# A change to a kernel

A Trainium2 kernel in raw Bass. Each change is traced through the code before it is run; then its result is given, and at the end why.

## The inputs

From the reference program:

~~~python
D_MODEL = 1024
BATCH = 1
SEQ = 256
DEPTH = 1
HEAD_DIM = 64
N_HEADS_MOBA = 8
N_HEADS_FOX = 8
MOBA_WIDTH = N_HEADS_MOBA * HEAD_DIM
FOX_WIDTH = N_HEADS_FOX * HEAD_DIM
MIX_WIDTH = MOBA_WIDTH + FOX_WIDTH
IN_WIDTH = 3 * MOBA_WIDTH + 3 * FOX_WIDTH + N_HEADS_FOX
MOBA_BLOCK = 256
MOBA_TOPK = 3
MOBA_QCHUNK = 64
FOX_QBLOCK = 128
N_BUCKETS = 32
MAX_DISTANCE = 128
N_MEM = 256
XATTN_HEADS = 4
XATTN_HEAD_DIM = D_MODEL // XATTN_HEADS
PEER_HEADS = 8
PEER_NKEYS = 128
PEER_N_EXPERTS = PEER_NKEYS * PEER_NKEYS
PEER_TOPK = 16
PEER_DKEY = 128
PEER_TOKEN_CHUNK = 128
EPS = 1e-6
NEG_INF = -1e30
kernel_name = "hymba_moba_fox_peer_layer"
_drawn_inputs = setup_inputs
def setup_inputs(seed: int = 0) -> dict:
    key = jax.random.key(seed)
    ks = jax.random.split(key, 24)
    nrm = lambda k, shape, s: jax.random.normal(k, shape, jnp.float32) * s
    gain = lambda k, shape: 1.0 + 0.01 * jax.random.normal(k, shape, jnp.float32)
    L = DEPTH
    return {
        "x": nrm(ks[0], (BATCH, SEQ, D_MODEL), 1.0),
        "mem": nrm(ks[1], (BATCH, N_MEM, D_MODEL), 1.0),
        "norm_mix": gain(ks[2], (L, D_MODEL)),
        "w_in": nrm(ks[3], (L, D_MODEL, IN_WIDTH), D_MODEL ** -0.5),
        "b_forget": 2.0 + 0.1 * jax.random.normal(ks[4], (L, N_HEADS_FOX), jnp.float32),
        "rel_bias": nrm(ks[5], (N_BUCKETS, N_HEADS_MOBA), 0.5),
        "g_moba_out": gain(ks[6], (L, MOBA_WIDTH)),
        "g_fox_out": gain(ks[7], (L, FOX_WIDTH)),
        "w_out": nrm(ks[8], (L, MIX_WIDTH, D_MODEL), MIX_WIDTH ** -0.5),
        "norm_xattn": gain(ks[9], (L, D_MODEL)),
        "norm_mem": gain(ks[10], (L, D_MODEL)),
        "w_xq": nrm(ks[11], (L, D_MODEL, D_MODEL), D_MODEL ** -0.5),
        "w_xk": nrm(ks[12], (L, D_MODEL, D_MODEL), D_MODEL ** -0.5),
        "w_xv": nrm(ks[13], (L, D_MODEL, D_MODEL), D_MODEL ** -0.5),
        "w_xo": nrm(ks[14], (L, D_MODEL, D_MODEL), D_MODEL ** -0.5),
        "norm_ffn": gain(ks[15], (L, D_MODEL)),
        "w_peer_query": nrm(ks[16], (L, D_MODEL, PEER_HEADS * PEER_DKEY), D_MODEL ** -0.5),
        "peer_subkeys_1": nrm(ks[17], (L, PEER_HEADS, PEER_NKEYS, PEER_DKEY // 2), (PEER_DKEY // 2) ** -0.5),
        "peer_subkeys_2": nrm(ks[18], (L, PEER_HEADS, PEER_NKEYS, PEER_DKEY // 2), (PEER_DKEY // 2) ** -0.5),
        "peer_expert_down": nrm(ks[19], (L, PEER_N_EXPERTS, D_MODEL), D_MODEL ** -0.5),
        "peer_expert_up": nrm(ks[20], (L, PEER_N_EXPERTS, D_MODEL), PEER_HEADS ** -0.5),
        "norm_final": gain(ks[21], (D_MODEL,)),
    }
def setup_inputs(seed=0):
    import zlib
    import numpy as np
    out = dict(_drawn_inputs(seed))
    spreads = {}
    factors = {'norm_mix': 3.129,
     'g_moba_out': 5.164,
     'g_fox_out': 5.415,
     'norm_xattn': 8.0,
     'norm_mem': 8.0,
     'norm_ffn': 35.944,
     'norm_final': 30.019}
    for name, (base, spread) in spreads.items():
        noise = np.random.default_rng([zlib.crc32(name.encode()), seed]).standard_normal(out[name].shape)
        drawn = base * np.exp(spread * noise) if base else spread * noise
        out[name] = __import__('jax').numpy.asarray(drawn.astype(out[name].dtype))
    for name, factor in factors.items():
        out[name] = (out[name] * factor).astype(out[name].dtype)
    return out
~~~

## The kernel

This version passes the check below. Parts that the changes do not touch are left out, as marked.

~~~python
import math
from contextlib import ExitStack
import numpy as np
import concourse.bass as bass
from concourse import mybir
P = 128
D = 1024
SEQ = 256
T = SEQ // P
M = 256
KC = D // P
HD = 64
NH = 8
BLK = 512
XH_N, XHD = 4, 256
PH, PK = 8, 16
NKEY = 128
N_BUCKETS, MAX_DISTANCE = 32, 128
EPS = 1e-6
NEG = -1e30
W_SLOTS = 6
MEM_SLOT = 5
HC = BLK // 2
NS = 6
NB = 2
RINGS = ((0, 6), (48, 8), (80, 10), (100, 12))
RING = RINGS[-1][1]
SIDE_END = 148
LAG = 4
SPT = PH * PK
FDIST = 384
# ... lines 32 to 45 left out
def hybrid_layer(nc, A, out, bias_scratch):
    f32, i32, u32, f32r = mybir.dt.float32, mybir.dt.int32, mybir.dt.uint32, mybir.dt.float32r
    ALU, ACT, AX = mybir.AluOpType, mybir.ActivationFunctionType, mybir.AxisListType
    expert_rows = A["expert_rows"]
    blocks = []
    for name, cols in (("w_in", 6), ("w_xk", 2), ("w_xv", 2), ("w_out", 2), ("w_xq", 2), ("w_xo", 2)):
        blocks += [(name, b) for b in range(cols)]
    SLOT = dict(zip(blocks, (0, 1, 2, 3, 4, 0, 1, 2, 3, 4, 0, 1, 2, 3, 4, MEM_SLOT)))
    NTH = {key: [k for k in blocks if SLOT[k] == SLOT[key]].index(key) + 1 for key in blocks}
    BEFORE = {key: [k for k in blocks if SLOT[k] == SLOT[key]][NTH[key] - 2] for key in blocks if NTH[key] > 1}
    halves = [(name, b, i) for name, b in blocks if name in ("w_xk", "w_xv", "w_in") for i in range(2)]
    HN = {key: q for q, key in enumerate(halves)}
    def half_job(q):
        name, b, i = halves[q]
        return {"w_xk": ("mK", b, i), "w_xv": ("mV", b, i), "w_in": ("winv" if i == 0 else "wina", b, i)}[name]
    def HN_of(st):
        return HN[({"mK": "w_xk", "mV": "w_xv"}[st[0]], st[1], st[2])]
    def quarters(name, t, i):
        return [(name, t, i, part) for part in range(4)]
    def high(q):
        return [("high", q, 0)] if q < len(halves) else []
    def low(q):
        return [("low", q, 0)] if q < len(halves) else []
    def head(t, h):
        return ([("PT", t, h)], [("S", t, h + 2)] if h + 2 < 2 * NH else [], [("O", t, h - 1)] if h else [])
    def whole_head(t, h):
        return sum(head(t, h), [])
    W_HALVES = 12
# ... lines 74 to 99 left out
    wout, xq = [quarters("wout", 0, b) for b in range(2)], [quarters("xq", 0, b) for b in range(2)]
    last = quarters(*half_job(len(halves) - 1))
# ... lines 102 to 105 left out
    for part in range(4):
# ... lines 107 to 114 left out
    main += [("o_out", 1, 0), ("o_root", 1, 0), ("o_out", 1, 1), ("o_root", 1, 1), ("o_scale", 1, 0), ("o_scale", 1, 1)]
    rest = [quarters("wout", 1, b) for b in range(2)]
    main += [("xo", 0, 0), ("oT", 1, 0), ("oT", 1, 1), ("xo", 0, 1), ("pT", 0, 0), ("y_start", 0, 0), ("square_p", 0, 0),
             ("pT", 0, 1), ("start", 0, 0), ("wq_first", 0, 0), ("sc_first", 0, 0), ("sc_first", 0, 1),
             ("y_start", 0, 1), ("root_p", 0, 0), ("top", 0, 0)]
    main += rest[1] + rest[0]
    slots = [((0, 0, 1, 2), ("wq", 0, 0)), (3, ("sc", 0, 0)), (3, ("sc", 0, 1)), ((11, 14, 16, 18), ("wq", 0, 1)), (12, ("root_x", 1, 0)),
             (13, ("xT", 1, 0)), (13, ("xT", 1, 1)), (16, ("rstd_x", 1, 0)), (23, ("sc", 0, 2)), (24, ("sc", 0, 3)),
             ((28, 31, 33, 36), ("xq", 1, 0)), ((38, 41, 43, 46), ("xq", 1, 1))]
    for h in range(XH_N):
# ... lines 125 to 128 left out
              (97, ("root_p", 1, 0)), (100, ("rstd_p", 1, 0)), ((101, 103, 105, 107), ("wq", 1, 0)),
              (111, ("sc", 1, 0)), (112, ("sc", 1, 1)), ((130, 132, 135, 137), ("wq", 1, 1)),
              (141, ("sc", 1, 2)), (142, ("sc", 1, 3))]
    HURRIED = (("wq", 0, 0), ("sc", 0, 0), ("sc", 0, 1))
    OWN = ("root_x", "rstd_x", "xnorm", "square_p", "root_p", "rstd_p")
    def after_slot(n, products):
        own = []
        for i, (at, st) in enumerate(slots):
            if products and isinstance(at, tuple):
                own += [(i, st + (part,)) for part, when in enumerate(at) if when == n]
            elif products:
                own += [(i, st + (None,))] if at == n else []
            else:
                last = at[-1] if isinstance(at, tuple) else at
                own += [(i, st)] if (last if st[0] in OWN else last + (1 if st in HURRIED else LAG)) == n else []
        own.sort(key=lambda e: (e[1][0] in ("xPT",), e[0]))
        return [st for _, st in own]
    def buffer(n):
        since, size = [r for r in RINGS if r[0] <= n][-1]
        return (n - since) % size
    def users(n):
        return [m for m in range(n) if buffer(m) == buffer(n)]
    FREED_BY = {2: ("wout", 1, 1), 4: ("wout", 1, 0), 6: ("xq", 1, 1), 8: ("xO", 1, XH_N - 1), 10: ("xo", 1, 1)}
    def block_heads(t, b):
        return range(1 if t == 0 and b == 0 else 4 * b, 4 * b + 4)
    TOP = ("keys", "key places", "keys out", "more keys", "more key places", "candidates", "sums", "sum places",
           "sums out", "more sums", "more sum places", "pairs", "ones", "picks", "experts", "gates")
    CHOICE = ("pairs", "ones", "picks", "experts")
    FIRST_TOP = TOP[:8] + tuple("first " + part for part in CHOICE) + TOP[8:11] + tuple(
        "last " + part for part in CHOICE) + TOP[15:]
    top_at = {}
    for H in range(1, T * PH):
        for j, part in enumerate(TOP):
            if H in (1, PH):
                n = (5 if H == 1 else SPT - 11) + j // 2
            elif H in (2, 4, PH + 1, PH + 2):
                n = {2: 13, 4: 41, PH + 1: SPT - 3, PH + 2: SPT + 9}[H] + 3 * j // 4
            else:
                n = (H - 1) * PK - (7 if H < 4 else 10) + j
            top_at.setdefault(n, []).append((part, H))
    def whole(steps, part):
        return [st[:3] for st in steps if len(st) == 3 or st[3] in (None, part)]
# ... lines 171 to 174 left out
    v_jobs = [st for st in ordered if st not in m_jobs and
              st[0] in ("gains", "memT", "hT", "forget", "skT", "winv", "S", "oT", "wout", "xT", "xO", "xo")]
    a_jobs = [st for st in ordered if st not in m_jobs and
              st[0] in ("bias", "wina", "PT", "xS", "xPT", "xq", "pT", "wq", "sc", "wq_first", "sc_first")]
    MN = {key: n for n, key in enumerate(m_jobs)}
    VN = {key: n for n, key in enumerate(v_jobs)}
    AN = {key: n for n, key in enumerate(a_jobs)}
    ctx = ExitStack()
    with ctx:
        def sb(name, shape, dt=f32):
            return ctx.enter_context(nc.sbuf_tensor(name, shape, dt))
        def pb(name, shape, dt=f32):
            return ctx.enter_context(nc.psum_tensor(name, shape, dt))
        def sem(name):
            return ctx.enter_context(nc.semaphore(name))
        first = ExitStack()
        with first:
            W_r, SPARE_r, QKVB_r, XH_r, SG_r, diag_r = [
                first.enter_context(nc.sbuf_tensor(name + "_r", shape, f32r))
                for name, shape in (("weights", [P, W_SLOTS, KC * BLK]), ("spare", [P, 4, D]), ("qkvb", [P, 8, D]),
                                    ("x_and_h", [P, T, 2, D]), ("scaled_gffn", [P, 2, D]), ("diag", [P, NS, P]))]
        W = sb("weights", [P, W_SLOTS, KC * BLK])
        SPARE = sb("spare", [P, 4, D])
        QKVB = sb("qkvb", [P, 8, D])
        XH = sb("x_and_h", [P, T, 2, D])
        SG = sb("scaled_gffn", [P, 2, D])
        diag = sb("diag", [P, NS, P])
        Q = QKVB[:, 0:2, :].rearrange("p t (c x) -> p t c x", c=KC)
        K = QKVB[:, 2:4, :].rearrange("p t (c x) -> p t c x", c=KC)
        V = QKVB[:, 4:6, :]
        B = QKVB[:, 6:8, :].rearrange("p a (h x) -> p (a h) x", h=4)
        X = [XH[:, t, 0, :] for t in range(T)]
        HTpage = [XH[:, t, 1, :] for t in range(T)]
        HT = [h.rearrange("p (c x) -> p c x", c=KC) for h in HTpage]
        KM = sb("mem_k", [P, KC, M])
        VM = sb("mem_v", [P, 2, D])
        XS = SG[:, 0, :]
        XQ = XS[:, :].rearrange("p (c x) -> p c x", c=KC)
        gffn = SG[:, 1, :]
        ident = sb("ident", [P, P])
        FM = sb("fox_mask", [P, SEQ])
        Ssb = sb("s_sb", [P, 2, SEQ])
        both = sb("probs_and_t", [P, 4, SEQ])
        Pr, PT = both[:, 0:2, :], both[:, 2:4, :]
        XPr = sb("x_probs", [P, 2, M])
        XPT = sb("x_probs_t", [P, 2, M])
        skT = sb("subkeys_t", [P, PH, NKEY])
# ... lines 222 to 238 left out
        kv = sb("key_vals", [P, 2, PK])
        ku = sb("key_idx", [P, 2, PK], u32)
        kf = sb("key_idx_f", [P, 2, PK])
        tv = sb("top_vals", [P, PK])
        pos = sb("top_pos", [P, PK], u32)
        pab = sb("pos_ab", [P, 2, PK], u32)
        pabf = sb("pos_ab_f", [P, 2, PK])
        hot = sb("one_hot", [P, 2, PK, PK])
        iota16 = sb("iota16", [P, PK])
        picked = sb("picked", [P, 2, PK])
        tneg = sb("top_neg", [P, 1])
        texp = sb("top_exp", [P, PK])
        tsum = sb("top_sum", [P, 1])
        tinv = sb("top_inv", [P, 1])
        IDX = sb("expert_idx", [P, 3, PK], i32)
        GATE = sb("gates", [P, 3, PK])
# ... lines 255 to 259 left out
        cand = Ssb[:, 0, :]
        sc = Ssb[:, 1, :].rearrange("p (a x) -> p a x", a=2)
        ROWS = [QKVB[:, 2 * i:2 * i + 2, :].rearrange("p a x -> p (a x)") for i in range(NB)]
# ... lines 263 to 266 left out
        def wslot(name, b):
            return SLOT[(name, b)]
        def wblk(name, b):
            return W[:, wslot(name, b), :].rearrange("p (k c) -> p k c", k=KC)
        SALL = [XH[:, 0, :, :].rearrange("p a x -> p (a x)"), W[:, wslot("w_xq", 1), 0:2 * D]]
        QR = [XS[:, :].rearrange("p (h x) -> p h x", h=PH),
# ... lines 273 to 277 left out
        YS = X
# ... lines 279 to 285 left out
        def half_block(q, of):
            wname, b, half = halves[q]
            return of[:, wslot(wname, b), :].rearrange("p (k c) -> p k c", k=KC)[:, :, half * HC:(half + 1) * HC]
# ... lines 289 to 294 left out
        YP = [y, v_pair]
        HP = [hp, a_pair]
        v_full, v_free = sem("v_full"), sem("v_free")
        a_full, a_free = sem("a_full"), sem("a_free")
# ... lines 299 to 318 left out
        top_in, top_exp, idx_ready, gate_ready = sem("top_in"), sem("top_e"), sem("idx_ready"), sem("gate_ready")
# ... lines 320 to 323 left out
        w_done, hp_ready, top_ch = sem("w_done"), sem("hp_ready"), sem("top_ch")
        out_ready, out_done = sem("out_ready"), sem("out_done")
        def bank_of(key):
            if key in MN:
                return mb[MN[key] % 2]
            return vb[VN[key] % 2] if key in VN else ab[AN[key] % 2]
        def full(key):
            if key in MN:
                return m_full, MN[key] + 1
            return (v_full, VN[key] + 1) if key in VN else (a_full, AN[key] + 1)
        def freed(key):
            if key in MN:
                by_vector = key[0] == "wout"
                return (m_added if by_vector else m_free,
                        len([k for k in m_jobs[:MN[key] + 1] if (k[0] == "wout") == by_vector]))
            return (v_free, VN[key] + 1) if key in VN else (a_free, AN[key] + 1)
        roots = [st for st in ordered if st[0] in ("root_m", "root_h", "o_root", "root_x", "root_p")]
        roots += [("root_y", 0, 0), ("root_y", 1, 0)]
        BY_STEPS = [st for st in roots if st[1] == 1 and st[0] in ("root_x", "root_p")] + [("root_y", 0, 0)]
        SUMS = {key: n + 1 for n, key in enumerate(roots)}
        SQ = {key: n + 1 for n, key in enumerate(st for st in roots if st not in BY_STEPS)}
        scales = [st for st in whole(main, 3) + [st for _, st in slots]
                  if st[0] in ("scale_m", "scale_h", "o_scale")]
        XN = {key: n + 1 for n, key in enumerate(scales)}
        SN = {key[1:]: n for n, key in enumerate(st for st in main if st[0] == "S")}
        def col(name, t, i):
            return {"root_m": i, "root_h": 2 + t, "o_root": 4 + 2 * t + i, "root_x": 8 + 2 * t,
                    "root_p": 9 + 2 * t, "root_y": 12 + t}[name]
# ... lines 352 to 354 left out
        def rms(name, t):
            return stat[:, col(name, t, 0):col(name, t, 0) + 1]
        MEM = [MEMS[:, 0, m, :] for m in range(2)]
        MEMT = [MEMS[:, 1, m, :].rearrange("p (c x) -> p c x", c=KC) for m in range(2)]
        block = ctx.enter_context(nc.Block())
        def load_gain(engine, r):
            name, lo, n = (("norm_mix", 0, 8), ("g_moba_out", 8, 4), ("g_fox_out", 12, 4), ("norm_xattn", 16, 8),
                           ("norm_mem", 24, 8), ("norm_ffn", 32, 8))[r]
            engine.dma_start(grow[lo:lo + n, :], A[name][0].rearrange("(k p) -> k p", p=P)).then_inc(ld_gain, 16)
        @block.sync
        def _(sp):
            def used_up(name, b):
                if name == "w_out":
                    return full(("wout", 1, b))
                return full(({"w_xk": "mK", "w_xv": "mV", "w_in": "wina"}[name], b, 1))
            def load_block(name, b):
                key = (name, b)
                if key in BEFORE:
                    sp.wait_ge(*used_up(*BEFORE[key]))
                src = A[name][0].rearrange("(k p) c -> p k c", p=P)[:, :, b * BLK:(b + 1) * BLK]
                sp.dma_start(W[:, SLOT[key], :].rearrange("p (k c) -> p k c", k=KC), src)\
                    .then_inc(w_full[SLOT[key]], 16)
# ... lines 377 to 432 left out
            def link(ins, n):
                ins.then_inc(pool_ch, 1)
                pool.wait_ge(pool_ch, n)
# ... lines 436 to 459 left out
        def _(act):
# ... lines 461 to 465 left out
            def square(key, src, junk):
                norm_n[0] += 1
                n = col(*key)
                nc.scalar.activation(junk, src, ACT.Square, scale=D ** -0.5 if key in BY_STEPS else 1.0,
                                     accum_out=stat[:, n:n + 1]).then_inc(sum_done, 1)
            def root(key, src, junk, width):
                square(key, src, junk)
                root_of_sum(key, width)
            def root_of_sum(key, width):
                n = col(*key)
                if key in BY_STEPS:
                    return
                act.wait_ge(sum_done, norm_n[0])
                nc.scalar.activation(stat[:, n:n + 1], stat[:, n:n + 1], ACT.Sqrt, bias=eps[:, 0:1],
                                     scale=1.0 / width).then_inc(sq_done, 1)
            def job(key):
                act.wait_ge(*full(key))
                return bank_of(key)
            def step(name, t, i):
# ... lines 485 to 574 left out
                elif name == "xPT":
                    src = job(key)
                    act.copy(XPT[:, i % 2, :], src[:, 0:M]).then_inc(a_free, 1)
                elif name == "square_p":
                    act.wait_ge(v_free, VN[("xo", t, 1)] + 1)
                    square(("root_p", t, 0), X[t], XS[:, :])
                elif name == "root_p":
                    root_of_sum(key, D)
                elif name in ("wq", "wq_first"):
                    src = job(key)
                    if name == "wq_first":
                        act.wait_ge(sum_done, norm_n[0])
                    hs = block_heads(t, i) if name == "wq" else range(1)
                    lo, hi = hs[0], hs[-1] + 1
                    act.copy(QR[t][:, lo:hi, :], src[:, (lo - 4 * i) * P:(hi - 4 * i) * P]
                             .rearrange("p (c x) -> p c x", x=P)).then_inc(freed(key)[0], 1)
                elif name in ("sc", "sc_first"):
                    src = job(key)
                    if t == 0:
                        act.wait_ge(hp_ready, 1)
                    dst = SALL[t].rearrange("p (h s x) -> p h s x", s=2, x=NKEY)
                    b = i // 2
                    hs = block_heads(t, b) if name == "sc" else range(1)
                    lo, hi = hs[0], hs[-1] + 1
                    act.copy(dst[:, lo:hi, i % 2, :], src[:, (lo - 4 * b) * NKEY:(hi - 4 * b) * NKEY]
                             .rearrange("p (h x) -> p h x", x=NKEY)).then_inc(freed(key)[0], 1)
            def top_softmax(H):
                act.wait_ge(top_in, H + 1)
                nc.scalar.activation(texp[:], tv[:], ACT.Exp, bias=tneg[:, 0:1], scale=rms("root_p", H // PH),
                                     accum_out=tsum[:, 0:1])\
                    .then_inc(top_exp, 1)
            def weight(n):
                i, H, k = n % NS, n // PK, n % PK
# ... lines 608 to 636 left out
        def _(dve):
            chain = [0]
            def link(ins):
                ins.then_inc(dve_ch, 1)
                chain[0] += 1
                dve.wait_ge(dve_ch, chain[0])
            def job(key):
                dve.wait_ge(*full(key))
                return bank_of(key)
            def rstd(key):
                c = col(*key)
                if key in BY_STEPS:
                    return rsqrt_by_steps(key, stat[:, c:c + 1])
                dve.wait_ge(sq_done, SQ[key])
                link(nc.vector.reciprocal(stat[:, c:c + 1], stat[:, c:c + 1]))
                return stat[:, c:c + 1]
# ... lines 653 to 667 left out
            def gained(key, half, dst, c0):
                src = job(key)
                gain = gcol[:, c0 + 4 * half:c0 + 4 * half + 4].unsqueeze(2).broadcast_to([P, 4, P])
                nc.vector.tensor_tensor(dst[:, 4 * half:4 * half + 4, :],
                                        src[:, :].rearrange("p (c x) -> p c x", c=4),
                                        gain, ALU.mult).then_inc(freed(key)[0], 1)
            def step(name, t, i):
                key = (name, t, i)
                if name == "top":
                    dve.wait_ge(io_ready, 1)
                    dve.wait_ge(a_free, AN[("sc_first", 0, 1)] + 1)
                    for part in FIRST_TOP:
                        if part == "sums out":
                            rstd(("root_p", 0, 0))
                        top_part(part, 0)
                if name == "gains":
                    src = job(key)
                    nc.vector.tensor_copy(gcol[:, :], src[:, 0:40]).then_inc(v_free, 1)
                    dve.wait_ge(v_free, VN[key] + 1)
                elif name == "scale_m":
                    r = rstd(("root_m", 0, i))
                    nc.vector.tensor_scalar(MEM[i], MEM[i], r, None, ALU.mult).then_inc(xs_done, 1)
                elif name == "scale_h":
                    r = rstd(("root_h", t, 0))
# ... lines 692 to 796 left out
                    nc.vector.tensor_scalar(m, m, rms("root_x", t), None, ALU.mult).then_inc(xmax, 1)
# ... lines 798 to 813 left out
            top_n = [0]
            def t_mark(ins):
                ins.then_inc(top_ch, 1)
                top_n[0] += 1
                return top_n[0]
            def after(k):
                dve.wait_ge(top_ch, k)
            top_mark = {}
            def top_part(part, H):
                H3, scores = H % 3, static_scores(H)
                lo = 8 if part.startswith("more") else 0
                ks = slice(0, PK)
                if part.startswith(("first", "last")):
                    ks = slice(0, 8) if part.startswith("first") else slice(8, PK)
                    part = part.split()[1]
                nk = ks.stop - ks.start
                side = [sc[:, s, :] if lo else scores[:, s * NKEY:(s + 1) * NKEY] for s in range(2)]
                if part in ("keys", "more keys"):
                    if lo == 0:
# ... lines 833 to 858 left out
                elif part in ("sum places", "more sum places"):
# ... lines 860 to 862 left out
                    if lo:
                        nc.vector.tensor_scalar(tneg[:, 0:1], tv[:, 0:1], -1.0, rms("root_p", H // PH),
                                                ALU.mult, ALU.mult).then_inc(top_in, 1)
                elif part == "sums out":
                    after(top_mark["sum places"])
                    top_mark[part] = t_mark(nc.vector.match_replace(cand[:, :], tv[:, 0:8], cand[:, :], -3e38))
                elif part == "pairs":
                    after(top_mark["sum places"])
                    t_mark(nc.vector.tensor_scalar(pab[:, 0, ks], pos[:, ks], 4, None, ALU.logical_shift_right))
                    after(t_mark(nc.vector.tensor_scalar(pab[:, 1, ks], pos[:, ks], 15, None, ALU.bitwise_and)))
                    top_mark[part] = t_mark(nc.vector.tensor_copy(pabf[:, :, ks], pab[:, :, ks]))
                elif part == "ones":
                    after(top_mark["pairs"])
                    for s in range(2):
                        top_mark[part] = t_mark(nc.vector.tensor_tensor(
                            hot[:, s, ks, :], pabf[:, s, ks].unsqueeze(2).broadcast_to([P, nk, PK]),
                            iota16[:, :].unsqueeze(1).broadcast_to([P, nk, PK]), ALU.is_equal))
                elif part == "picks":
                    after(top_mark["ones"])
                    for s in range(2):
                        top_mark[part] = t_mark(nc.vector.tensor_tensor(
                            hot[:, s, ks, :], hot[:, s, ks, :],
                            kf[:, s, :].unsqueeze(1).broadcast_to([P, nk, PK]), ALU.mult))
                elif part == "experts":
                    after(top_mark["picks"])
                    after(t_mark(nc.vector.tensor_reduce(picked[:, :, ks], hot[:, :, ks, :], AX.X, ALU.add)))
                    nc.vector.scalar_tensor_tensor(out=IDX[:, H3, ks], in0=picked[:, 0, ks], scalar=float(NKEY),
                                                   in1=picked[:, 1, ks], op0=ALU.mult, op1=ALU.add)\
                        .then_inc(idx_ready, 1)
                elif part == "gates":
                    dve.wait_ge(top_exp, H + 1)
                    after(t_mark(nc.vector.reciprocal(tinv[:, :], tsum[:, :])))
                    nc.vector.tensor_scalar(GATE[:, H3, :], texp[:, :], tinv[:, 0:1], None, ALU.mult)\
                        .then_inc(gate_ready, 1)
                    dve.sem_clear(top_ch)
            def static_scores(H):
                return SALL[H // PH][:, (H % PH) * 2 * NKEY:(H % PH + 1) * 2 * NKEY]
            def dot(n):
                i, rows = n % NS, ROWS[buffer(n)][:, 0:D]
                dve.wait_ge(row_in[buffer(n)], 16 * (len(users(n)) + 1))
                if n >= NS:
                    dve.wait_ge(gelu_done, n - NS + 1)
                nc.vector.tensor_tensor_reduce(out=rows, in0=HP[n // SPT][:, :], in1=rows,
                                               scale=1.0, scalar=0.0, op0=ALU.mult, op1=ALU.add,
                                               accum_out=dots[:, i:i + 1]).then_inc(dot_done, 1)
            def start_second():
                dve.wait_ge(a_free, len(a_jobs))
                nc.vector.tensor_tensor(HP[1][:, :], X[1], gffn[:, :], ALU.mult).then_inc(hp_ready, 1)
            def finish(t, rows):
                r = rstd(("root_y", t, 0))
                dve.wait_ge(ld_gfin, 16)
                nc.vector.scalar_tensor_tensor(out=YS[t], in0=rows, scalar=r, in1=gfin,
                                               op0=ALU.mult, op1=ALU.mult).then_inc(out_ready, 1)
            for st in whole(main, 3):
                step(*st)
            scores_from = {1: ("sc", 0, 1), 4: ("sc", 0, 3), PH: ("sc", 1, 1), PH + 4: ("sc", 1, 3)}
            for n in range(T * SPT):
                if n == SPT:
                    start_second()
                if n % SPT == 0:
                    dve.wait_ge(hp_ready, n // SPT + 1)
                dot(n)
                if n < SIDE_END:
                    for st in after_slot(n, False):
                        step(*st)
                for part, H in top_at.get(n, []):
                    if part == "keys" and H in scores_from:
                        dve.wait_ge(*freed(scores_from[H]))
                    top_part(part, H)
                if n == SPT + NS:
# ... lines 933 to 936 left out
        def _(pe):
            def bank_for(key):
                before = MN if key in MN else VN if key in VN else AN
                jobs = m_jobs if key in MN else v_jobs if key in VN else a_jobs
                if before[key] >= 2:
                    pe.wait_ge(*freed(jobs[before[key] - 2]))
                return bank_of(key)
            def weights(name, b):
                pe.wait_ge(w_full[SLOT[(name, b)]], 16 * NTH[(name, b)])
                return wblk(name, b)
            def transposes(key, rows, half):
                bank = bank_for(key)
                for c in range(4):
                    k = 4 * half + c
                    ins = nc.tensor.transpose(bank[:, c * P:(c + 1) * P], rows[:, k * P:(k + 1) * P], ident[:, :])
                ins.then_inc(full(key)[0], 1)
            def product(bank, lo, n, lhs, rhs, chunks=KC, some=None):
                for k in some or range(chunks):
                    ins = nc.tensor.matmul(bank[:, lo:lo + n], lhs(k), rhs(k), start=(k == 0), stop=(k == chunks - 1))
                return ins
            def split_product(bank, lo, n, a_high, a_low, b_high, b_low, some=range(KC), first=False):
                for k in some:
                    if first and k % 4 == 0:
                        pe.wait_ge(first_low, k // 4 + 1)
                        pe.wait_ge(hl_ready, T * (k // 4 + 1))
                    for p, (a, b) in enumerate(((a_high, b_high), (a_high, b_low), (a_low, b_high))):
                        ins = nc.tensor.matmul(bank[:, lo:lo + n], a(k), b(k),
                                               start=(k == 0 and p == 0), stop=(k == KC - 1 and p == 2))
                return ins
            def h_high(k):
                return HH_r[:, :, k * P:(k + 1) * P]
            def h_low(k):
                return HL_r[:, :, k * P:(k + 1) * P]
            def mem_high(k):
                return MH_r[:, :, k * P:(k + 1) * P]
            def mem_low(k):
                return ML_r[:, :, k * P:(k + 1) * P]
# ... lines 974 to 986 left out
            def quarter(part):
                return range(4) if part is None else range(part, part + 1)
            def step(name, t, i, part=None):
# ... lines 990 to 1123 left out
                elif name == "pT":
                    pe.wait_ge(*freed(("xo", t, i)))
                    transposes(key, X[t], i)
                elif name == "y_start":
                    pe.wait_ge(*freed(("xo", t, i)))
                    pe.wait_ge(o_raw, 2 * T)
                    y_start(t, i)
                elif name in ("wq", "wq_first"):
                    w, bank = w_query[i], bank_of(key)
                    if begins:
                        pe.wait_ge(ld_query[i], 16)
                        pe.wait_ge(*freed(("pT", t, 0 if name == "wq_first" else 1)))
                        if key == late_query[0]:
                            pe.wait_ge(dot_done, SPT)
                        bank_for(key)
                    if name == "wq_first":
                        product(bank, 0, P, lambda k: w[:, k, 0:P], lambda k: HT[t][:, k, :], some=range(4))
                        pe.wait_ge(*freed(("pT", t, 1)))
                        ins = product(bank, 0, P, lambda k: w[:, k, 0:P], lambda k: HT[t][:, k, :], some=range(4, KC))
                    for c in quarter(part) if name == "wq" else []:
                        if 4 * i + c in block_heads(t, i):
                            ins = product(bank, c * P, P, lambda k: w[:, k, c * P:(c + 1) * P],
                                          lambda k: HT[t][:, k, :])
                    if ends:
                        ins.then_inc(full(key)[0], 1)
                elif name in ("sc", "sc_first"):
                    quad, lo = i // 2, (i % 2) * HD
                    pe.wait_ge(*freed(("wq" if name == "sc" else "wq_first", t, quad)))
                    bank = bank_for(key)
                    for h in block_heads(t, quad) if name == "sc" else range(1):
                        hh = h - 4 * quad
                        ins = nc.tensor.matmul(bank[:, hh * NKEY:(hh + 1) * NKEY], QR[t][lo:lo + HD, h, :],
                                               skT[lo:lo + HD, h, :], start=True, stop=True)
                    ins.then_inc(full(key)[0], 1)
            def y_start(t, b):
                nc.tensor.matmul(YP[t][:, b * BLK:(b + 1) * BLK], ident[:, :], X[t][:, b * BLK:(b + 1) * BLK],
                                 start=True, stop=False)
            def up(n, i, r, t, last):
                pe.wait_ge(diag_done, n + 1)
                for b in range(2):
                    ins = nc.tensor.matmul(YP[t][:, b * BLK:(b + 1) * BLK], diag[:, i, :],
                                           ROWS[r][:, D + b * BLK:D + (b + 1) * BLK], start=False, stop=last)
                ins.then_inc(up_used, 1)
            def flat_up(n):
                up(n, n % NS, buffer(n), n // SPT, n % SPT == SPT - 1)
            def warm(products):
                for _ in range(products):
                    nc.tensor.matmul(y[:, 0:P], ident[:, :], ident[:, :], start=True, stop=True)
# ... lines 1172 to 1195 left out
INPUTS = ["x", "mem", "norm_mix", "w_in", "b_forget", "rel_bias", "g_moba_out", "g_fox_out", "w_out", "norm_xattn",
          "norm_mem", "w_xq", "w_xk", "w_xv", "w_xo", "norm_ffn", "w_peer_query", "peer_subkeys_1",
          "peer_subkeys_2", "peer_expert_down", "peer_expert_up", "norm_final"]
def kernel(**inputs):
# ... lines 1200 to 1208 left out
    for key, a in arrays.items():
        aps[key[3:]] = nc.dram_tensor(key, a.shape, mybir.dt.from_np(a.dtype), kind="ExternalInput").ap()
    out = nc.dram_tensor("out", (1, SEQ, D), mybir.dt.float32, kind="ExternalOutput").ap()
    bias_scratch = nc.dram_tensor("bias_scratch", (NH, P, FDIST), mybir.dt.float32).ap()
# ... lines 1213 to 1216 left out
~~~

## The check

Each version is built for the chip and then run in the instruction-level simulator with its race detector on. The run must end, and the outputs must be finite and agree with the reference within bounds. A version can fail by a data race, a semaphore race, a deadlock, NaN or inf, wrong values, a read of memory that it has not written, or a refusal by the build. The simulator fills memory that was never written with NaN and refuses most reads of bytes that still belong to an earlier tile.

## Change 1, to the kernel above

~~~diff
--- before.py
+++ after.py
@@ -118,7 +118,8 @@
              ("pT", 0, 1), ("start", 0, 0), ("wq_first", 0, 0), ("sc_first", 0, 0), ("sc_first", 0, 1),
              ("y_start", 0, 1), ("root_p", 0, 0), ("top", 0, 0)]
     main += rest[1] + rest[0]
-    slots = [((0, 0, 1, 2), ("wq", 0, 0)), (3, ("sc", 0, 0)), (3, ("sc", 0, 1)), ((11, 14, 16, 18), ("wq", 0, 1)), (12, ("root_x", 1, 0)),
+    slots = [(0, ("wq_next", 0, 0)), (1, ("sc_next", 0, 0)), (1, ("sc_next", 0, 1)), ((4, 4, 4, 7), ("wq", 0, 0)),
+             (9, ("sc", 0, 0)), (9, ("sc", 0, 1)), ((11, 14, 16, 18), ("wq", 0, 1)), (12, ("root_x", 1, 0)),
              (13, ("xT", 1, 0)), (13, ("xT", 1, 1)), (16, ("rstd_x", 1, 0)), (23, ("sc", 0, 2)), (24, ("sc", 0, 3)),
              ((28, 31, 33, 36), ("xq", 1, 0)), ((38, 41, 43, 46), ("xq", 1, 1))]
     for h in range(XH_N):
@@ -129,7 +130,7 @@
               (97, ("root_p", 1, 0)), (100, ("rstd_p", 1, 0)), ((101, 103, 105, 107), ("wq", 1, 0)),
               (111, ("sc", 1, 0)), (112, ("sc", 1, 1)), ((130, 132, 135, 137), ("wq", 1, 1)),
               (141, ("sc", 1, 2)), (142, ("sc", 1, 3))]
-    HURRIED = (("wq", 0, 0), ("sc", 0, 0), ("sc", 0, 1))
+    HURRIED = (("wq_next", 0, 0), ("sc_next", 0, 0), ("sc_next", 0, 1), ("wq", 0, 0), ("sc", 0, 0), ("sc", 0, 1))
     OWN = ("root_x", "rstd_x", "xnorm", "square_p", "root_p", "rstd_p")
     def after_slot(n, products):
         own = []
@@ -149,18 +150,19 @@
     def users(n):
         return [m for m in range(n) if buffer(m) == buffer(n)]
     FREED_BY = {2: ("wout", 1, 1), 4: ("wout", 1, 0), 6: ("xq", 1, 1), 8: ("xO", 1, XH_N - 1), 10: ("xo", 1, 1)}
-    def block_heads(t, b):
-        return range(1 if t == 0 and b == 0 else 4 * b, 4 * b + 4)
+    def block_heads(name, t, b):
+        if name.endswith("_first"):
+            return range(1)
+        if name.endswith("_next"):
+            return range(1, 2)
+        return range(2 if t == 0 and b == 0 else 4 * b, 4 * b + 4)
     TOP = ("keys", "key places", "keys out", "more keys", "more key places", "candidates", "sums", "sum places",
            "sums out", "more sums", "more sum places", "pairs", "ones", "picks", "experts", "gates")
-    CHOICE = ("pairs", "ones", "picks", "experts")
-    FIRST_TOP = TOP[:8] + tuple("first " + part for part in CHOICE) + TOP[8:11] + tuple(
-        "last " + part for part in CHOICE) + TOP[15:]
     top_at = {}
     for H in range(1, T * PH):
         for j, part in enumerate(TOP):
             if H in (1, PH):
-                n = (5 if H == 1 else SPT - 11) + j // 2
+                n = (4 if H == 1 else SPT - 11) + j // 2
             elif H in (2, 4, PH + 1, PH + 2):
                 n = {2: 13, 4: 41, PH + 1: SPT - 3, PH + 2: SPT + 9}[H] + 3 * j // 4
             else:
@@ -175,7 +177,8 @@
     v_jobs = [st for st in ordered if st not in m_jobs and
               st[0] in ("gains", "memT", "hT", "forget", "skT", "winv", "S", "oT", "wout", "xT", "xO", "xo")]
     a_jobs = [st for st in ordered if st not in m_jobs and
-              st[0] in ("bias", "wina", "PT", "xS", "xPT", "xq", "pT", "wq", "sc", "wq_first", "sc_first")]
+              st[0] in ("bias", "wina", "PT", "xS", "xPT", "xq", "pT", "wq", "sc", "wq_first", "sc_first",
+                                                                "wq_next", "sc_next")]
     MN = {key: n for n, key in enumerate(m_jobs)}
     VN = {key: n for n, key in enumerate(v_jobs)}
     AN = {key: n for n, key in enumerate(a_jobs)}
@@ -580,21 +583,25 @@
                     square(("root_p", t, 0), X[t], XS[:, :])
                 elif name == "root_p":
                     root_of_sum(key, D)
-                elif name in ("wq", "wq_first"):
+                elif name in ("wq", "wq_first", "wq_next"):
                     src = job(key)
                     if name == "wq_first":
                         act.wait_ge(sum_done, norm_n[0])
-                    hs = block_heads(t, i) if name == "wq" else range(1)
+                    hs = block_heads(name, t, i)
                     lo, hi = hs[0], hs[-1] + 1
                     act.copy(QR[t][:, lo:hi, :], src[:, (lo - 4 * i) * P:(hi - 4 * i) * P]
                              .rearrange("p (c x) -> p c x", x=P)).then_inc(freed(key)[0], 1)
-                elif name in ("sc", "sc_first"):
+                elif name == "sc_next":
+                    src = job(key)
+                    act.wait_ge(hp_ready, 1)
+                    act.copy(SALL[0][:, (2 + i) * NKEY:(3 + i) * NKEY], src[:, 0:NKEY]).then_inc(a_free, 1)
+                elif name == "sc":
                     src = job(key)
                     if t == 0:
                         act.wait_ge(hp_ready, 1)
                     dst = SALL[t].rearrange("p (h s x) -> p h s x", s=2, x=NKEY)
                     b = i // 2
-                    hs = block_heads(t, b) if name == "sc" else range(1)
+                    hs = block_heads(name, t, b)
                     lo, hi = hs[0], hs[-1] + 1
                     act.copy(dst[:, lo:hi, i % 2, :], src[:, (lo - 4 * b) * NKEY:(hi - 4 * b) * NKEY]
                              .rearrange("p (h x) -> p h x", x=NKEY)).then_inc(freed(key)[0], 1)
@@ -675,11 +682,7 @@
                 key = (name, t, i)
                 if name == "top":
                     dve.wait_ge(io_ready, 1)
-                    dve.wait_ge(a_free, AN[("sc_first", 0, 1)] + 1)
-                    for part in FIRST_TOP:
-                        if part == "sums out":
-                            rstd(("root_p", 0, 0))
-                        top_part(part, 0)
+                    first_head([job(("sc_first", 0, s))[:, 0:NKEY] for s in range(2)])
                 if name == "gains":
                     src = job(key)
                     nc.vector.tensor_copy(gcol[:, :], src[:, 0:40]).then_inc(v_free, 1)
@@ -819,14 +822,81 @@
             def after(k):
                 dve.wait_ge(top_ch, k)
             top_mark = {}
+            def first_head(side):
+                blocks = cand[:, :].rearrange("p (i j a b) -> p i j a b", i=2, j=2, a=8)
+                low, high = slice(0, 8), slice(8, PK)
+                def experts(ks, nk, nb):
+                    for s in range(2):
+                        m = t_mark(nc.vector.tensor_tensor(
+                            hot[:, s, ks, 0:nb], pabf[:, s, ks].unsqueeze(2).broadcast_to([P, nk, nb]),
+                            iota16[:, 0:nb].unsqueeze(1).broadcast_to([P, nk, nb]), ALU.is_equal))
+                    after(m)
+                    for s in range(2):
+                        m = t_mark(nc.vector.tensor_tensor(
+                            hot[:, s, ks, 0:nb], hot[:, s, ks, 0:nb],
+                            kf[:, s, 0:nb].unsqueeze(1).broadcast_to([P, nk, nb]), ALU.mult))
+                    after(m)
+                    after(t_mark(nc.vector.tensor_reduce(picked[:, :, ks], hot[:, :, ks, 0:nb], AX.X, ALU.add)))
+                    nc.vector.scalar_tensor_tensor(out=IDX[:, 0, ks], in0=picked[:, 0, ks], scalar=float(NKEY),
+                                                   in1=picked[:, 1, ks], op0=ALU.mult, op1=ALU.add)\
+                        .then_inc(idx_ready, 1)
+                for s in range(2):
+                    m = t_mark(nc.vector.max(kv[:, s, low], side[s]))
+                after(m)
+                for s in range(2):
+                    places = t_mark(nc.vector.max_index(ku[:, s, low], kv[:, s, low], side[s]))
+                sums = t_mark(nc.vector.tensor_tensor(blocks[:, 0, 0], kv[:, 0, low].unsqueeze(2).broadcast_to([P, 8, 8]),
+                                                      kv[:, 1, low].unsqueeze(1).broadcast_to([P, 8, 8]), ALU.add))
+                after(sums)
+                after(t_mark(nc.vector.max(tv[:, low], cand[:, 0:64])))
+                after(t_mark(nc.vector.max_index(pos[:, low], tv[:, low], cand[:, 0:64])))
+                t_mark(nc.vector.tensor_scalar(pab[:, 0, low], pos[:, low], 3, None, ALU.logical_shift_right))
+                m = t_mark(nc.vector.tensor_scalar(pab[:, 1, low], pos[:, low], 7, None, ALU.bitwise_and))
+                t_mark(nc.vector.tensor_copy(kf[:, :, low], ku[:, :, low]))
+                after(m)
+                after(t_mark(nc.vector.tensor_copy(pabf[:, :, low], pab[:, :, low])))
+                experts(low, 8, 8)
+                for s in range(2):
+                    nc.vector.match_replace(sc[:, s, :], kv[:, s, low], side[s], -3e38).then_inc(a_free, 1)
+                    dve.wait_ge(*freed(("sc_first", 0, s)))
+                rstd(("root_p", 0, 0))
+                for s in range(2):
+                    m = t_mark(nc.vector.max(kv[:, s, high], sc[:, s, :]))
+                after(m)
+                for s in range(2):
+                    places = t_mark(nc.vector.max_index(ku[:, s, high], kv[:, s, high], sc[:, s, :]))
+                t_mark(nc.vector.tensor_tensor(blocks[:, 0, 1], kv[:, 0, low].unsqueeze(2).broadcast_to([P, 8, 8]),
+                                               kv[:, 1, high].unsqueeze(1).broadcast_to([P, 8, 8]), ALU.add))
+                for j, of in enumerate((low, high)):
+                    m = t_mark(nc.vector.tensor_tensor(
+                        blocks[:, 1, j], kv[:, 0, high].unsqueeze(2).broadcast_to([P, 8, 8]),
+                        kv[:, 1, of].unsqueeze(1).broadcast_to([P, 8, 8]), ALU.add))
+                after(m)
+                after(t_mark(nc.vector.match_replace(cand[:, :], tv[:, low], cand[:, :], -3e38)))
+                after(t_mark(nc.vector.max(tv[:, high], cand[:, :])))
+                nc.vector.tensor_scalar(tneg[:, 0:1], tv[:, 0:1], -1.0, rms("root_p", 0), ALU.mult, ALU.mult)\
+                    .then_inc(top_in, 1)
+                after(t_mark(nc.vector.max_index(pos[:, high], tv[:, high], cand[:, :])))
+                of_pos = pab[:, :, :].rearrange("p s (h x) -> p (s h) x", h=2)
+                as_f = picked[:, :, :].rearrange("p s (h x) -> p (s h) x", h=2)
+                for r, (by, mask) in enumerate(((4, 8), (3, 8), (3, 7))):
+                    t_mark(nc.vector.tensor_scalar(of_pos[:, r, :], pos[:, high], by, mask, ALU.logical_shift_right,
+                                                   ALU.bitwise_and))
+                m = t_mark(nc.vector.tensor_scalar(of_pos[:, 3, :], pos[:, high], 7, None, ALU.bitwise_and))
+                t_mark(nc.vector.tensor_copy(kf[:, :, high], ku[:, :, high]))
+                after(m)
+                after(t_mark(nc.vector.tensor_copy(as_f, of_pos)))
+                after(t_mark(nc.vector.tensor_tensor(pabf[:, :, high], as_f[:, 0:2, :], as_f[:, 2:4, :], ALU.add)))
+                experts(high, 8, PK)
+                dve.wait_ge(top_exp, 1)
+                after(t_mark(nc.vector.reciprocal(tinv[:, :], tsum[:, :])))
+                nc.vector.tensor_scalar(GATE[:, 0, :], texp[:, :], tinv[:, 0:1], None, ALU.mult)\
+                    .then_inc(gate_ready, 1)
+                dve.sem_clear(top_ch)
+                top_n[0] = 0
             def top_part(part, H):
                 H3, scores = H % 3, static_scores(H)
                 lo = 8 if part.startswith("more") else 0
-                ks = slice(0, PK)
-                if part.startswith(("first", "last")):
-                    ks = slice(0, 8) if part.startswith("first") else slice(8, PK)
-                    part = part.split()[1]
-                nk = ks.stop - ks.start
                 side = [sc[:, s, :] if lo else scores[:, s * NKEY:(s + 1) * NKEY] for s in range(2)]
                 if part in ("keys", "more keys"):
                     if lo == 0:
@@ -868,26 +938,26 @@
                     top_mark[part] = t_mark(nc.vector.match_replace(cand[:, :], tv[:, 0:8], cand[:, :], -3e38))
                 elif part == "pairs":
                     after(top_mark["sum places"])
-                    t_mark(nc.vector.tensor_scalar(pab[:, 0, ks], pos[:, ks], 4, None, ALU.logical_shift_right))
-                    after(t_mark(nc.vector.tensor_scalar(pab[:, 1, ks], pos[:, ks], 15, None, ALU.bitwise_and)))
-                    top_mark[part] = t_mark(nc.vector.tensor_copy(pabf[:, :, ks], pab[:, :, ks]))
+                    t_mark(nc.vector.tensor_scalar(pab[:, 0, :], pos[:, :], 4, None, ALU.logical_shift_right))
+                    after(t_mark(nc.vector.tensor_scalar(pab[:, 1, :], pos[:, :], 15, None, ALU.bitwise_and)))
+                    top_mark[part] = t_mark(nc.vector.tensor_copy(pabf[:, :, :], pab[:, :, :]))
                 elif part == "ones":
                     after(top_mark["pairs"])
                     for s in range(2):
                         top_mark[part] = t_mark(nc.vector.tensor_tensor(
-                            hot[:, s, ks, :], pabf[:, s, ks].unsqueeze(2).broadcast_to([P, nk, PK]),
-                            iota16[:, :].unsqueeze(1).broadcast_to([P, nk, PK]), ALU.is_equal))
+                            hot[:, s, :, :], pabf[:, s, :].unsqueeze(2).broadcast_to([P, PK, PK]),
+                            iota16[:, :].unsqueeze(1).broadcast_to([P, PK, PK]), ALU.is_equal))
                 elif part == "picks":
                     after(top_mark["ones"])
                     for s in range(2):
                         top_mark[part] = t_mark(nc.vector.tensor_tensor(
-                            hot[:, s, ks, :], hot[:, s, ks, :],
-                            kf[:, s, :].unsqueeze(1).broadcast_to([P, nk, PK]), ALU.mult))
+                            hot[:, s, :, :], hot[:, s, :, :],
+                            kf[:, s, :].unsqueeze(1).broadcast_to([P, PK, PK]), ALU.mult))
                 elif part == "experts":
                     after(top_mark["picks"])
-                    after(t_mark(nc.vector.tensor_reduce(picked[:, :, ks], hot[:, :, ks, :], AX.X, ALU.add)))
-                    nc.vector.scalar_tensor_tensor(out=IDX[:, H3, ks], in0=picked[:, 0, ks], scalar=float(NKEY),
-                                                   in1=picked[:, 1, ks], op0=ALU.mult, op1=ALU.add)\
+                    after(t_mark(nc.vector.tensor_reduce(picked[:, :, :], hot[:, :, :, :], AX.X, ALU.add)))
+                    nc.vector.scalar_tensor_tensor(out=IDX[:, H3, :], in0=picked[:, 0, :], scalar=float(NKEY),
+                                                   in1=picked[:, 1, :], op0=ALU.mult, op1=ALU.add)\
                         .then_inc(idx_ready, 1)
                 elif part == "gates":
                     dve.wait_ge(top_exp, H + 1)
@@ -913,15 +983,19 @@
                 dve.wait_ge(ld_gfin, 16)
                 nc.vector.scalar_tensor_tensor(out=YS[t], in0=rows, scalar=r, in1=gfin,
                                                op0=ALU.mult, op1=ALU.mult).then_inc(out_ready, 1)
+            after_dots = ("wout", 1, 0)
             for st in whole(main, 3):
-                step(*st)
-            scores_from = {1: ("sc", 0, 1), 4: ("sc", 0, 3), PH: ("sc", 1, 1), PH + 4: ("sc", 1, 3)}
+                if st != after_dots:
+                    step(*st)
+            scores_from = {1: ("sc_next", 0, 1), 2: ("sc", 0, 1), 4: ("sc", 0, 3), PH: ("sc", 1, 1), PH + 4: ("sc", 1, 3)}
             for n in range(T * SPT):
                 if n == SPT:
                     start_second()
                 if n % SPT == 0:
                     dve.wait_ge(hp_ready, n // SPT + 1)
                 dot(n)
+                if n == 1:
+                    step(*after_dots)
                 if n < SIDE_END:
                     for st in after_slot(n, False):
                         step(*st)
@@ -1128,29 +1202,36 @@
                     pe.wait_ge(*freed(("xo", t, i)))
                     pe.wait_ge(o_raw, 2 * T)
                     y_start(t, i)
-                elif name in ("wq", "wq_first"):
+                elif name in ("wq", "wq_first", "wq_next"):
                     w, bank = w_query[i], bank_of(key)
                     if begins:
                         pe.wait_ge(ld_query[i], 16)
                         pe.wait_ge(*freed(("pT", t, 0 if name == "wq_first" else 1)))
                         if key == late_query[0]:
                             pe.wait_ge(dot_done, SPT)
+                        if name == "wq_next":
+                            pe.wait_ge(*freed(("sc_first", 0, 1)))
                         bank_for(key)
                     if name == "wq_first":
                         product(bank, 0, P, lambda k: w[:, k, 0:P], lambda k: HT[t][:, k, :], some=range(4))
                         pe.wait_ge(*freed(("pT", t, 1)))
                         ins = product(bank, 0, P, lambda k: w[:, k, 0:P], lambda k: HT[t][:, k, :], some=range(4, KC))
-                    for c in quarter(part) if name == "wq" else []:
-                        if 4 * i + c in block_heads(t, i):
+                    for c in quarter(part) if name != "wq_first" else []:
+                        if 4 * i + c in block_heads(name, t, i):
                             ins = product(bank, c * P, P, lambda k: w[:, k, c * P:(c + 1) * P],
                                           lambda k: HT[t][:, k, :])
                     if ends:
                         ins.then_inc(full(key)[0], 1)
-                elif name in ("sc", "sc_first"):
+                elif name in ("sc_first", "sc_next"):
+                    pe.wait_ge(*freed((name.replace("sc", "wq"), 0, 0)))
+                    bank, h, lo = bank_for(key), block_heads(name, 0, 0)[0], i * HD
+                    nc.tensor.matmul(bank[:, 0:NKEY], QR[0][lo:lo + HD, h, :], skT[lo:lo + HD, h, :],
+                                     start=True, stop=True).then_inc(full(key)[0], 1)
+                elif name == "sc":
                     quad, lo = i // 2, (i % 2) * HD
-                    pe.wait_ge(*freed(("wq" if name == "sc" else "wq_first", t, quad)))
+                    pe.wait_ge(*freed(("wq", t, quad)))
                     bank = bank_for(key)
-                    for h in block_heads(t, quad) if name == "sc" else range(1):
+                    for h in block_heads(name, t, quad):
                         hh = h - 4 * quad
                         ins = nc.tensor.matmul(bank[:, hh * NKEY:(hh + 1) * NKEY], QR[t][lo:lo + HD, h, :],
                                                skT[lo:lo + HD, h, :], start=True, stop=True)
~~~

### Trace

1. The hunks, in order.
- Slots: new `wq_next`/`sc_next` at 0, 1, 1; `("wq",0,0)` moves to (4,4,4,7), its `sc` to 9. `HURRIED` grows.
- `block_heads` takes a name; `FIRST_TOP` goes; H=1 parts start at slot 4.
- `a_jobs` gains two names, so banks `ab[AN % 2]` and counts on `a_full`/`a_free` shift.
- Scalar: `sc_first` loses its copy; `wq_next` and `sc_next` copy into `QR[0]` and `SALL[0]`.
- Vector: `first_head` replaces the parts for H=0 and reads PSUM directly; it touches `kv, ku, kf, cand, sc, tv, pos, pab, pabf, hot, picked, IDX, GATE`, `a_free`, `top_ch`, `top_in`, `idx_ready`, `gate_ready`.
- `top_part` loses its `ks` slices; `("wout",1,0)` runs after `dot(1)`; `scores_from` changes.
- Tensor: `wq_next`, `sc_next` and a split `sc_first` branch.

2. Who frees the `sc_first` banks? Let `wq_first` have AN = n; the two `sc_first` are n+1 and n+2, in opposite banks. Scalar's branches no longer match `sc_first`, so it adds nothing. Vector does `match_replace(...).then_inc(a_free, 1)` twice, each time followed by a wait for `freed(("sc_first",0,s))`, which is n+2 and n+3. The total still equals `len(a_jobs)`, which `start_second` awaits.

3. Can increments of `a_free` from Scalar and Vector meet each other's waits? `sc_first` matmuls wait `freed(wq_first)`, so all Scalar increments up to n+1 precede `a_full`, which precedes Vector's two. The next Scalar increment is `wq_next`'s, and Tensor issues that job only after `pe.wait_ge(*freed(("sc_first", 0, 1)))`. One chain orders the three groups.

4. PSUM collisions: the Trainium skill's PSUM page says that two engines in one bank and quadrant at once are an error. `sc_first` 1 takes `wq_first`'s bank after its copy is freed. Vector reads both banks until the second `match_replace`; the explicit wait in step 3 keeps `wq_next` out. Each Vector instruction has at most one PSUM tensor input; outputs are SBUF. Legal.

5. `first_head`, first half. `max` twice, `after(m)`, two `max_index`, then sums into `blocks[:,0,0]`, which is `cand[:, 0:64]`. `after(sums)` also counts the two `max_index`. `max`, `max_index`, shift by 3, and with 7: place a*8+b decodes to a and b. The best eight sums always lie in the 8 by 8 corner. The `kf` copy follows `m`, but the awaited `pabf` copy has a later count, so `kf` is complete before `experts(low, 8, 8)`.

6. Second half. `sc` comes from PSUM and is awaited through `a_free`. `max` high, `after`, `max_index`, then three blocks, `after(m)`: 256 columns written, all before the whole-`cand` `match_replace`. Places have bits i, j, aaa, bbb. `(4, 8)` gives 8i, `(3, 8)` gives 8j, `(3, 7)` gives a, the last gives b. `as_f[:, 0:2] + as_f[:, 2:4]` is 8i+a and 8j+b, the ranks wanted by `kf`. The values agree.

7. Does `as_f` destroy live data in `picked`? `experts(low)`'s last instruction reads it and carries only `idx_ready`. Vector then issues and awaits many later instructions, the `match_replace` pair first; the skill's PSUM page calls this queue strict FIFO. The pab overwrite follows the awaited `pabf` copy, and `experts(high)` writes `picked` after the awaited add.

8. Does `sem_clear(top_ch)` race? The reciprocal is the last mark and is awaited with the whole count; `top_n[0] = 0` follows. `top_in` is raised once after `tv` high was awaited and after `rstd`. `io_ready` still covers `iota16`. `idx_ready` still rises twice for H=0.

9. A wait disappeared: `top` used to await Scalar's copies. Now `a_full` of `sc_first` implies only that Scalar passed `wq_first`. Those copies wrote `SALL[0]`, which is not read for H=0 any more. `hp_ready`, needed before scores overwrite `X[0]`, is now in `sc_next`. `y_start(0, 1)` reads `X[0]` on Tensor ahead of `wq_next`, and matmuls complete in order, so `sc_next`'s write comes after.

10. Head numbers. `wq_next`: part None gives c = 1, bank columns 128:256, copied to `QR[:, 1:2]`. `sc_next` uses h=1 and columns 0:128, stored at `(2+i)*128`, that is 256 and 384: head 1. `wq` 0,0: parts 0 and 1 issue nothing, 2 and 3 do; `ins` exists at part 3. `sc` writes heads 2 and 3 at 512:1024. Each has a writer before its reader: H=1 waits `sc_next`, H=2 `sc` 0,1.

11. Progress. Scalar does `wq_next` after slot 1, `sc_next` after 2, `wq` after 8, `sc` after 10. Vector asks at slots 4 and 13, having issued `dot(4)` and `dot(13)`. Tensor asks for `sc_next` 0 freed at slot 4, and for `wq` freed at 9. Each is behind in slots, so no cycle shows. H=1 spans 4 to 11 and H=2 starts at 13, so their `top_ch` uses do not mix. The place of `top_softmax(1)` on Scalar is left out.

12. Does the moved `wout` stall a gather? `FREED_BY` ties `("wout",1,0)` to buffer 4. `dot(0)` and `dot(1)` use `ROWS[0]` and `ROWS[1]` in `QKVB`, and n < 6 needs no `gelu_done`. `("wout",1,1)` still runs before the loop, so buffer 2 is free. Tensor's product for it depends on a bank two jobs back, not on itself. The next Vector job on those semaphores comes after slot 13, so the counts keep their order; `root_x` is at 12. The gather code is left out.

13. Weighing: no fault follows from the printed lines. The riskiest access is Vector's direct read of the `sc_first` banks, closed by Tensor's `freed(("sc_first", 0, 1))` wait before `wq_next`. Residual risk lies in unseen Scalar slot placement. The forecast is a pass.

Verdict before the run: it passes the check (chance of passing: 77 in 100).

### Result

The version passed the check. It also gave the right result on a Trainium2 chip.

## Why change 1 passed

A near version failed with a data race:

~~~text
PsumBankConflict: PSUM bank conflict (core 0): PE WRITE(a_bank) and the earlier PE WRITE(a_bank) both use PSUM bank 2, partitions 0-31, and nothing orders them: the earlier instruction is PE instruction #1372 and engine PE is only synchronized with PE instructions through #1371. PSUM collision: two Tensor Engine matmuls from different row tiles (stationary operands at SBUF partitions 0 and 64, tiling mode 64x128) write the same PSUM bank quadrant (partitions 0-127 and 0-127) without ordering. The PE array runs different row tiles of one tiling mode concurrently; on trn2 this is NRT error 1004 (PSUM_COLLISION) at 4 or more fp32 columns per matmul and silently wrong sums at 1-2 columns.
[cut]
~~~

From that version to this one (the hunks that bear on the fault; 4 others are left out):

~~~diff
--- before.py
+++ after.py
@@ -116,8 +116,8 @@
     rest = [quarters("wout", 1, b) for b in range(2)]
     main += [("xo", 0, 0), ("oT", 1, 0), ("oT", 1, 1), ("xo", 0, 1), ("pT", 0, 0), ("y_start", 0, 0), ("square_p", 0, 0),
-             ("pT", 0, 1), ("start", 0, 0), ("wq_first", 0, 0), ("sc_first", 0, 0),
+             ("pT", 0, 1), ("start", 0, 0), ("wq_first", 0, 0), ("sc_first", 0, 0), ("sc_first", 0, 1),
              ("y_start", 0, 1), ("root_p", 0, 0), ("top", 0, 0)]
     main += rest[1] + rest[0]
-    slots = [(0, ("wq_next", 0, 0)), (1, ("sc_next", 0, 0)), ((4, 4, 4, 7), ("wq", 0, 0)),
+    slots = [(0, ("wq_next", 0, 0)), (1, ("sc_next", 0, 0)), (1, ("sc_next", 0, 1)), ((4, 4, 4, 7), ("wq", 0, 0)),
              (9, ("sc", 0, 0)), (9, ("sc", 0, 1)), ((11, 14, 16, 18), ("wq", 0, 1)), (12, ("root_x", 1, 0)),
              (13, ("xT", 1, 0)), (13, ("xT", 1, 1)), (16, ("rstd_x", 1, 0)), (23, ("sc", 0, 2)), (24, ("sc", 0, 3)),
@@ -595,5 +595,5 @@
                     src = job(key)
                     act.wait_ge(hp_ready, 1)
-                    act.copy(SALL[0][:, 2 * NKEY:4 * NKEY], src[:, 0:2 * NKEY]).then_inc(a_free, 1)
+                    act.copy(SALL[0][:, (2 + i) * NKEY:(3 + i) * NKEY], src[:, 0:NKEY]).then_inc(a_free, 1)
                 elif name == "sc":
                     src = job(key)
@@ -683,5 +683,5 @@
                 if name == "top":
                     dve.wait_ge(io_ready, 1)
-                    first_head(job(("sc_first", 0, 0)))
+                    first_head([job(("sc_first", 0, s))[:, 0:NKEY] for s in range(2)])
                 if name == "gains":
                     src = job(key)
@@ -858,9 +857,8 @@
                 after(t_mark(nc.vector.tensor_copy(pabf[:, :, low], pab[:, :, low])))
                 experts(low, 8, 8)
-                t_mark(nc.vector.match_replace(sc[:, 0, :], kv[:, 0, low], side[0], -3e38))
-                nc.vector.match_replace(sc[:, 1, :], kv[:, 1, low], side[1], -3e38).then_inc(a_free, 1)
-                dve.wait_ge(*freed(("sc_first", 0, 0)))
-                nc.vector.tensor_scalar(tneg[:, 0:1], tv[:, 0:1], -1.0, rstd(("root_p", 0, 0)),
-                                        ALU.mult, ALU.mult).then_inc(top_in, 1)
+                for s in range(2):
+                    nc.vector.match_replace(sc[:, s, :], kv[:, s, low], side[s], -3e38).then_inc(a_free, 1)
+                    dve.wait_ge(*freed(("sc_first", 0, s)))
+                rstd(("root_p", 0, 0))
                 for s in range(2):
                     m = t_mark(nc.vector.max(kv[:, s, high], sc[:, s, :]))
@@ -1211,5 +1211,5 @@
                             pe.wait_ge(dot_done, SPT)
                         if name == "wq_next":
-                            pe.wait_ge(*freed(("sc_first", 0, 0)))
+                            pe.wait_ge(*freed(("sc_first", 0, 1)))
                         bank_for(key)
                     if name == "wq_first":
@@ -1225,9 +1225,7 @@
                 elif name in ("sc_first", "sc_next"):
                     pe.wait_ge(*freed((name.replace("sc", "wq"), 0, 0)))
-                    bank, h = bank_for(key), block_heads(name, 0, 0)[0]
-                    for s in range(2):
-                        ins = nc.tensor.matmul(bank[:, s * NKEY:(s + 1) * NKEY], QR[0][s * HD:(s + 1) * HD, h, :],
-                                               skT[s * HD:(s + 1) * HD, h, :], start=True, stop=True)
-                    ins.then_inc(full(key)[0], 1)
+                    bank, h, lo = bank_for(key), block_heads(name, 0, 0)[0], i * HD
+                    nc.tensor.matmul(bank[:, 0:NKEY], QR[0][lo:lo + HD, h, :], skT[lo:lo + HD, h, :],
+                                     start=True, stop=True).then_inc(full(key)[0], 1)
                 elif name == "sc":
                     quad, lo = i // 2, (i % 2) * HD
~~~

The place easiest to break is the pair of 64-row score products of one head. Their stationary operands `QR[0][lo:lo + HD, h, :]` start at partitions 0 and 64, so they run in different row tiles.

The rule, from the Trainium skill's PSUM page and from the message, is that two Tensor Engine writes from different row tiles of one tiling mode must not meet unordered in one bank and quadrant. Program order on that engine does not order them.

The near version issued both products in one job, `for s in range(2)` into `bank[:, s * NKEY:(s + 1) * NKEY]`, with one increment after the second. Disjoint columns did not help: the message reports rows 0 and 64 in bank 2. Whether it met the `sc_first` or the `sc_next` pair is not named; the first is likely.

Here each product is its own job: `bank, h, lo = bank_for(key), block_heads(name, 0, 0)[0], i * HD`. Consecutive numbers AN alternate through `ab[AN[key] % 2]`, so the pair lies in two banks. A bank returns only after `pe.wait_ge(*freed(jobs[before[key] - 2]))`. That also keeps `sc_next` 0 off the bank of `sc_first` 1 until Vector's `match_replace` has freed it.

The trace in hindsight. The forecast was right, but the trace reached it without testing the real risk. Step 2 has the deciding fact, "in opposite banks", and uses it only for counting. Step 4 tests collisions between engines, not two Tensor Engine row tiles, and step 13 ranks Vector's read of the banks as the riskiest access. `freed` gives n+2 and n+3, the place bits decode as stated, and H=1 spans slots 4 to 11. Step 11 (Scalar's order) and step 12 (what `FREED_BY` keys mean, the gather) rest partly on left-out lines; the pass settles progress for this build.

To carry over. When score products with 64-row operands at partitions 0 and 64 are regrouped into jobs, check that the two never write one PSUM bank without a wait or an explicit drain between them, even in disjoint columns.
